# Expert-weight ring widened from 22 to 24 slots, with bias loads, row staging and accumulator start rearranged around it

A Trainium2 kernel in raw Bass, reviewed for correctness before it was run.

## The reference

~~~python
import jax
import jax.numpy as jnp
from jax import lax
import numpy as np
D_MODEL = 1024
BATCH = 1
SEQ = 256
DEPTH = 1
RET_HEADS = 4
RET_DK = 64
RET_DV = 128
RET_CHUNK = 128
RET_THETA = 10000.0
MOBA_HEADS = 8
MOBA_DH = 64
MOBA_BLOCK = 256
MOBA_TOPK = 3
MOBA_Q_CHUNK = 16
ROPE_THETA = 500000.0
ROPE_DIM = MOBA_DH // 4
RET_QK_W = RET_HEADS * RET_DK
RET_V_W = RET_HEADS * RET_DV
MOBA_W = MOBA_HEADS * MOBA_DH
D_MIX = RET_V_W + MOBA_W
D_IN = 2 * RET_QK_W + 2 * RET_V_W + 3 * MOBA_W
SPLITS = [int(v) for v in np.cumsum([RET_QK_W, RET_QK_W, RET_V_W, RET_V_W, MOBA_W, MOBA_W])]
N_EXPERTS = 32
TOP_K = 4
D_EXPERT = D_MODEL
SWIGLU_LIMIT = 7.0
SWIGLU_ALPHA = 1.702
MOE_BLOCK = 256
RMS_EPS = 1e-5
GN_EPS = 1e-6
NEG_INF = -1e30
kernel_name = "hybrid_retention_moba_moe_layer"
def rms_norm(x, w):
    xf = x.astype(jnp.float32)
    y = xf * lax.rsqrt(jnp.mean(xf * xf, axis=-1, keepdims=True) + RMS_EPS)
    return (y * w.astype(jnp.float32)).astype(x.dtype)
def rotary(x, pos, rot_dim, theta):
    half = rot_dim // 2
    inv_freq = theta ** (-2.0 * jnp.arange(half, dtype=jnp.float32) / rot_dim)
    ang = pos.astype(jnp.float32)[:, None] * inv_freq[None, :]
    cos = jnp.cos(ang)[None, :, None, :]
    sin = jnp.sin(ang)[None, :, None, :]
    xf = x.astype(jnp.float32)
    x1 = xf[..., :half]
    x2 = xf[..., half:rot_dim]
    out = jnp.concatenate([x1 * cos - x2 * sin, x1 * sin + x2 * cos, xf[..., rot_dim:]], axis=-1)
    return out.astype(x.dtype)
def retention(q, k, v):
    b, s, h, dk = q.shape
    dv = v.shape[-1]
    c = RET_CHUNK
    nc = s // c
    to_chunks = lambda t: t.reshape(b, nc, c, h, t.shape[-1]).transpose(0, 3, 1, 2, 4).astype(jnp.float32)
    qc = to_chunks(q)
    kc = to_chunks(k) * (dk ** -0.5)
    vc = to_chunks(v)
    log_g = jnp.log1p(-jnp.exp2(-5.0 - jnp.arange(h, dtype=jnp.float32)))
    idx = jnp.arange(c, dtype=jnp.float32)
    rel = idx[:, None] - idx[None, :]
    decay = jnp.where(rel >= 0, jnp.exp(log_g[:, None, None] * jnp.maximum(rel, 0.0)), 0.0)
    scores = jnp.einsum("bhcnd,bhcmd->bhcnm", qc, kc) * decay[:, None]
    inner = jnp.einsum("bhcnm,bhcme->bhcne", scores, vc)
    zeta = jnp.exp(log_g[:, None] * (c - 1.0 - idx))
    chunk_state = jnp.einsum("bhcmd,bhcme->bhcde", kc * zeta[:, None, :, None], vc)
    chunk_decay = jnp.exp(log_g * c)[:, None, None]
    def step(r, u):
        return chunk_decay * r + u, r
    _, r_prev = lax.scan(step, jnp.zeros((b, h, dk, dv), jnp.float32), chunk_state.transpose(2, 0, 1, 3, 4))
    r_prev = r_prev.transpose(1, 2, 0, 3, 4)
    xi = jnp.exp(log_g[:, None] * (idx + 1.0))
    cross = jnp.einsum("bhcnd,bhcde->bhcne", qc * xi[:, None, :, None], r_prev)
    return (inner + cross).transpose(0, 2, 3, 1, 4).reshape(b, s, h, dv)
def moba_attention(q, k, v):
    b, h, s, d = q.shape
    nb = -(-s // MOBA_BLOCK)
    sp = nb * MOBA_BLOCK
    pad = [(0, 0), (0, 0), (0, sp - s), (0, 0)]
    q = jnp.pad(q, pad)
    k = jnp.pad(k, pad)
    v = jnp.pad(v, pad)
    kb = k.reshape(b, h, nb, MOBA_BLOCK, d)
    vb = v.reshape(b, h, nb, MOBA_BLOCK, d)
    k_mean = jnp.mean(kb.astype(jnp.float32), axis=3)
    gate = jnp.einsum("bhsd,bhnd->bhsn", q.astype(jnp.float32), k_mean)
    q_blk = jnp.arange(sp) // MOBA_BLOCK
    fully_past = jnp.arange(nb)[None, :] < q_blk[:, None]
    gate = jnp.where(fully_past, gate, NEG_INF)
    k_sel = max(1, min(MOBA_TOPK, nb - 1))
    _, sel = lax.top_k(gate, k_sel)
    nq = sp // MOBA_Q_CHUNK
    qs = q.reshape(b, h, nq, MOBA_Q_CHUNK, d).transpose(2, 0, 1, 3, 4)
    sels = sel.reshape(b, h, nq, MOBA_Q_CHUNK, k_sel).transpose(2, 0, 1, 3, 4)
    gather = jax.vmap(jax.vmap(lambda blocks, ids: blocks[ids]))
    scale = d ** -0.5
    key_in_blk = jnp.arange(MOBA_BLOCK)
    slot_ids = jnp.arange(k_sel)
    def query_chunk(args):
        ci, q_c, sel_c = args
        q0 = ci * MOBA_Q_CHUNK
        blk = q0 // MOBA_BLOCK
        k_own = lax.dynamic_index_in_dim(kb, blk, axis=2, keepdims=False)
        v_own = lax.dynamic_index_in_dim(vb, blk, axis=2, keepdims=False)
        k_g = gather(kb, sel_c)
        v_g = gather(vb, sel_c)
        s_own = jnp.einsum("bhqd,bhld->bhql", q_c, k_own, preferred_element_type=jnp.float32) * scale
        q_in_blk = q0 % MOBA_BLOCK + jnp.arange(MOBA_Q_CHUNK)
        s_own = jnp.where(key_in_blk[None, :] <= q_in_blk[:, None], s_own, NEG_INF)
        s_sel = jnp.einsum("bhqd,bhqkld->bhqkl", q_c, k_g, preferred_element_type=jnp.float32) * scale
        s_sel = jnp.where((slot_ids < blk)[:, None], s_sel, NEG_INF)
        n_sel = k_sel * MOBA_BLOCK
        logits = jnp.concatenate([s_sel.reshape(b, h, MOBA_Q_CHUNK, n_sel), s_own], axis=-1)
        p = jax.nn.softmax(logits, axis=-1)
        p_sel = p[..., :n_sel].reshape(b, h, MOBA_Q_CHUNK, k_sel, MOBA_BLOCK).astype(v.dtype)
        p_own = p[..., n_sel:].astype(v.dtype)
        return (jnp.einsum("bhqkl,bhqkld->bhqd", p_sel, v_g, preferred_element_type=jnp.float32)
                + jnp.einsum("bhql,bhld->bhqd", p_own, v_own, preferred_element_type=jnp.float32))
    out = lax.map(query_chunk, (jnp.arange(nq), qs, sels))
    return out.transpose(1, 2, 0, 3, 4).reshape(b, h, sp, d)[:, :, :s]
def clamped_swiglu(u):
    gate, lin = jnp.split(u, 2, axis=-1)
    gate = jnp.minimum(gate, SWIGLU_LIMIT)
    lin = jnp.clip(lin, -SWIGLU_LIMIT, SWIGLU_LIMIT)
    return gate * jax.nn.sigmoid(SWIGLU_ALPHA * gate) * (lin + 1.0)
def moe_ffn(h, w_router, b_router, w1, b1, w2, b2):
    n, d = h.shape
    logits = jnp.dot(h, w_router, preferred_element_type=jnp.float32) + b_router.astype(jnp.float32)
    top_logit, top_e = lax.top_k(logits, TOP_K)
    gate = jax.nn.softmax(top_logit, axis=-1)
    n_pairs = n * TOP_K
    e_flat = top_e.reshape(n_pairs)
    order = jnp.argsort(e_flat).astype(jnp.int32)
    e_sorted = e_flat[order]
    counts = jnp.bincount(e_flat, length=N_EXPERTS).astype(jnp.int32)
    padded = (counts + MOE_BLOCK - 1) // MOE_BLOCK * MOE_BLOCK
    start = jnp.cumsum(counts) - counts
    pad_end = jnp.cumsum(padded)
    pad_start = pad_end - padded
    dest = pad_start[e_sorted] + jnp.arange(n_pairs, dtype=jnp.int32) - start[e_sorted]
    n_blocks = -(-n_pairs // MOE_BLOCK) + N_EXPERTS
    slot_pair = jnp.full((n_blocks * MOE_BLOCK,), n_pairs, dtype=jnp.int32).at[dest].set(order)
    slot_tok = slot_pair // TOP_K
    slot_gate = jnp.concatenate([gate.reshape(n_pairs), jnp.zeros((1,), gate.dtype)])[slot_pair]
    block_expert = jnp.minimum(
        jnp.searchsorted(pad_end, jnp.arange(n_blocks, dtype=jnp.int32) * MOE_BLOCK, side="right"),
        N_EXPERTS - 1)
    h_pad = jnp.concatenate([h, jnp.zeros((1, d), h.dtype)], axis=0)
    def expert_block(acc, xs):
        tok, g, e = xs
        u = jnp.dot(h_pad[tok], w1[e], preferred_element_type=jnp.float32) + b1[e]
        y = jnp.dot(clamped_swiglu(u).astype(h.dtype), w2[e], preferred_element_type=jnp.float32) + b2[e]
        return acc.at[tok].add(y * g[:, None]), None
    acc, _ = lax.scan(expert_block, jnp.zeros((n + 1, d), jnp.float32),
                      (slot_tok.reshape(n_blocks, MOE_BLOCK), slot_gate.reshape(n_blocks, MOE_BLOCK), block_expert))
    return acc[:n].astype(h.dtype)
def setup_inputs(seed: int = 0) -> dict:
    key = jax.random.key(seed)
    ks = jax.random.split(key, 13)
    f32 = jnp.float32
    nrm = lambda k, shape, scale: jax.random.normal(k, shape, f32) * scale
    return {
        "x": nrm(ks[0], (BATCH, SEQ, D_MODEL), 1.0),
        "norm1_w": 1.0 + nrm(ks[1], (DEPTH, D_MODEL), 0.02),
        "w_in": nrm(ks[2], (DEPTH, D_MODEL, D_IN), D_MODEL ** -0.5),
        "ret_norm_w": 1.0 + nrm(ks[3], (DEPTH, RET_V_W), 0.02),
        "w_out": nrm(ks[4], (DEPTH, D_MIX, D_MODEL), D_MIX ** -0.5),
        "norm2_w": 1.0 + nrm(ks[5], (DEPTH, D_MODEL), 0.02),
        "w_router": nrm(ks[6], (DEPTH, D_MODEL, N_EXPERTS), D_MODEL ** -0.5),
        "b_router": nrm(ks[7], (DEPTH, N_EXPERTS), 0.01),
        "w1": nrm(ks[8], (DEPTH, N_EXPERTS, D_MODEL, 2 * D_EXPERT), D_MODEL ** -0.5),
        "b1": nrm(ks[9], (DEPTH, N_EXPERTS, 2 * D_EXPERT), 0.01),
        "w2": nrm(ks[10], (DEPTH, N_EXPERTS, D_EXPERT, D_MODEL), D_EXPERT ** -0.5),
        "b2": nrm(ks[11], (DEPTH, N_EXPERTS, D_MODEL), 0.01),
        "final_norm_w": 1.0 + nrm(ks[12], (D_MODEL,), 0.02),
    }
def reference(x, norm1_w, w_in, ret_norm_w, w_out, norm2_w, w_router, b_router, w1, b1, w2, b2, final_norm_w):
    b, s, d = x.shape
    pos = jnp.arange(s)
    for i in range(DEPTH):
        h = rms_norm(x, norm1_w[i])
        proj = jnp.dot(h, w_in[i])
        rq, rk, rv, rg, mq, mk, mv = jnp.split(proj, SPLITS, axis=-1)
        rq = rotary(rq.reshape(b, s, RET_HEADS, RET_DK), pos, RET_DK, RET_THETA)
        rk = rotary(rk.reshape(b, s, RET_HEADS, RET_DK), pos, RET_DK, RET_THETA)
        ret = retention(rq, rk, rv.reshape(b, s, RET_HEADS, RET_DV))
        mu = jnp.mean(ret, axis=-1, keepdims=True)
        var = jnp.mean(jnp.square(ret - mu), axis=-1, keepdims=True)
        ret = ((ret - mu) * lax.rsqrt(var + GN_EPS)).reshape(b, s, RET_V_W) * ret_norm_w[i].astype(jnp.float32)
        ret = (jax.nn.silu(rg.astype(jnp.float32)) * ret).astype(x.dtype)
        mq = rotary(mq.reshape(b, s, MOBA_HEADS, MOBA_DH), pos, ROPE_DIM, ROPE_THETA).transpose(0, 2, 1, 3)
        mk = rotary(mk.reshape(b, s, MOBA_HEADS, MOBA_DH), pos, ROPE_DIM, ROPE_THETA).transpose(0, 2, 1, 3)
        mv = mv.reshape(b, s, MOBA_HEADS, MOBA_DH).transpose(0, 2, 1, 3)
        moba = moba_attention(mq, mk, mv).transpose(0, 2, 1, 3).reshape(b, s, MOBA_W).astype(x.dtype)
        x = x + jnp.dot(jnp.concatenate([ret, moba], axis=-1), w_out[i])
        h2 = rms_norm(x, norm2_w[i]).reshape(b * s, d)
        x = x + moe_ffn(h2, w_router[i], b_router[i], w1[i], b1[i], w2[i], b2[i]).reshape(b, s, d)
    return rms_norm(x, final_norm_w)
_drawn_inputs = setup_inputs
def setup_inputs(seed=0):
    import zlib
    import numpy as np
    out = dict(_drawn_inputs(seed))
    spreads = {}
    factors = {'b1': 8.0, 'b2': 8.0, 'final_norm_w': 2.884}
    for name, (base, spread) in spreads.items():
        noise = np.random.default_rng([zlib.crc32(name.encode()), seed]).standard_normal(out[name].shape)
        drawn = base * np.exp(spread * noise) if base else spread * noise
        out[name] = jnp.asarray(drawn.astype(out[name].dtype))
    for name, factor in factors.items():
        out[name] = (out[name] * factor).astype(out[name].dtype)
    return out
~~~

## The kernel before

This version passed the check below.

Parts that the change does not touch are left out, as marked.

~~~python
import concourse.bass as bass
from concourse import mybir
from contextlib import ExitStack
F32 = mybir.dt.float32
BF16 = mybir.dt.bfloat16
I32 = mybir.dt.int32
ALU = mybir.AluOpType
ACT = mybir.ActivationFunctionType
AX = mybir.AxisListType
P = 128
SEQ = 256
T = SEQ // P
D = 1024
C = D // P
RET_HEADS, RET_DK, RET_DV = 4, 64, 128
MOBA_HEADS, MOBA_DH, MOBA_ROPE = 8, 64, 16
D_IN = 3072
E = 32
TOPK = 4
F = 1024
SLOTS = 64
ROUNDS = SEQ // SLOTS
BANK = 512
LIMIT, ALPHA = 7.0, 1.702
RMS_EPS, GN_EPS = 1e-5, 1e-6
SLOTS_1M = 22
SLOT_COLS = 2048
PAIRS = SLOTS_1M // 2
WIN_COLS = SLOT_COLS // C
WIN_CHUNKS = D_IN // WIN_COLS
WOUT_CHUNKS = C // 2
HEAD_CHUNKS = WIN_CHUNKS + WOUT_CHUNKS
W1_CHUNKS = C // 2
W2_CHUNKS = C // 4
STEP_CHUNKS = W1_CHUNKS + W2_CHUNKS
ROUND_CHUNKS = E * STEP_CHUNKS
PEEL = 9
UNROLL = 11
ITERS = (E - PEEL - 1) // UNROLL
TURNS = UNROLL * STEP_CHUNKS // PAIRS
LAST = E - 1
assert PEEL + ITERS * UNROLL + 1 == E and TURNS * PAIRS == UNROLL * STEP_CHUNKS
SENTINEL = 3.0e38
LT_BANK, LOGIT_BANK = (3, 0), (1, 4)
WARM_TOPK, WARM_PLACE = 24, 16
WARM_X, WARM_WIN = 32, 48
RQ, RK, RV, RG, MQ, MK, MV = 0, 256, 512, 1024, 1536, 2048, 2560
CHUNK_COL = [MQ, MK, MQ + 256, MK + 256, MV, MV + 256, RQ, RK, RV, RV + 256, RG, RG + 256]
FIRST_ORDER = [0, 1, 2, 3, 4, 5, 10, 6, 8, 7, 9]
WOUT_ORDER = [2, 3, 0, 1]
KEPT_PARTS = [("ident", P), ("slot", 2 * SLOTS), ("row", E)]
HEAD_PARTS = [("before", P), ("causal", P), ("decay", RET_HEADS * SEQ), ("ret_cos", T * RET_DK), ("ret_sin", T * RET_DK),
              ("moba_cos", T * MOBA_ROPE), ("moba_sin", T * MOBA_ROPE)]
KEPT_COLS = sum(n for _, n in KEPT_PARTS)
HEAD_COLS = sum(n for _, n in HEAD_PARTS)
LATE_PARTS = [("wr", C * E), ("logits", T * (E + TOPK)), ("marked", T * (E + TOPK)), ("expl", T * E), ("brb", E)]
def col(e):
    return slice(e, e + 1) if isinstance(e, int) else bass.ds(e, 1)
def half_cols(half):
    return slice(half * BANK, (half + 1) * BANK)
def local_expert(i, j):
    return i * UNROLL + j
def step_chunks(j):
    return W1_CHUNKS if j == 0 else W2_CHUNKS if j == E else STEP_CHUNKS
# ... lines 65 to 74 left out
def layer_kernel(nc, x, norm1_w, w_in, ret_norm_w, w_out, norm2_w, w_router, b_router,
# ... lines 76 to 83 left out
    with ctx:
        def sb(name, shape, dt=F32):
            return ctx.enter_context(nc.sbuf_tensor(name, shape, dt))
        def sem(name):
            return ctx.enter_context(nc.semaphore(name))
        ctx.enter_context(nc.allow_non_contiguous_dma(reason="norm weights, one element per partition and tile"))
        PS = ctx.enter_context(nc.psum_tensor("PS", [P, 8 * BANK], F32))
        def bank(b, n=1):
            return PS[:, b * BANK:(b + n) * BANK]
        ring = sb("ring", [P, SLOTS_1M, SLOT_COLS])
        cst = sb("cst", [P, KEPT_COLS])
        resid = sb("resid", [P, T, D])
        work = sb("work", [P, 12 * SEQ + 4 * 3 * P])
        nat_flat = ring[:, HEAD_CHUNKS:HEAD_CHUNKS + 3, :].rearrange("p s n -> p (s n)")
        nat = nat_flat.rearrange("p (t n) -> p t n", t=T)
        mixT = ring[:, HEAD_CHUNKS + 3, :].rearrange("p (c n) -> p c n", c=C)
        hT = ring[:, HEAD_CHUNKS + 4, :].rearrange("p (t c n) -> p t c n", t=T, c=C)
        head_cst = ring[:, HEAD_CHUNKS + 5, 0:HEAD_COLS]
        late = sb("late", [P, BANK])
        n1w = sb("n1w", [P, C])
        n2w = sb("n2w", [P, C])
        stat = sb("stat", [P, 64])
        gn_rstd = sb("gn_rstd", [P, T * RET_HEADS])
        top = sb("top", [P, T, 8])
        gates = sb("gates", [P, T, E])
        member = sb("member", [P, T, E], BF16)
        before_w = sb("before_w", [P, P], BF16)
        ones_w = sb("ones_w", [P, P], BF16)
# ... lines 112 to 132 left out
        bn = c_at["expl"][:, 0:T * RET_HEADS * 6].rearrange("p (g s) -> p g s", s=6)
        gn = c_at["expl"][:, T * RET_HEADS * 6:T * RET_HEADS * 8].rearrange("p (g s) -> p g s", s=2)
        resid_v = resid[:, :, :].rearrange("p t (q i s) -> p t q s i", q=C // 2, s=2)
        def x_cols(t, c):
            return resid_v[:, t, c // 2, c % 2, :]
        decay = c_at["decay"].rearrange("p (h n) -> p h n", h=RET_HEADS)
        slot_id = c_at["slot"]
        row_id = c_at["row"]
        ret_cos = c_at["ret_cos"].rearrange("p (t d) -> p t d", t=T)
        ret_sin = c_at["ret_sin"].rearrange("p (t d) -> p t d", t=T)
        moba_cos = c_at["moba_cos"].rearrange("p (t d) -> p t d", t=T)
        moba_sin = c_at["moba_sin"].rearrange("p (t d) -> p t d", t=T)
        qkT = work[:, 0:12 * SEQ].rearrange("p (i n) -> p i n", n=SEQ)
        prob = work[:, 3072:3840].rearrange("p (s n) -> p s n", s=2)
        probT = work[:, 3840:4608].rearrange("p (s n) -> p s n", s=2)
        decayed = prob
        retw = nat[:, 0, MQ:MQ + 512]
        ret = nat[:, :, RQ:RQ + 512]
        h2T = work[:, 0:2048].rearrange("p (t c n) -> p t c n", t=T, c=C)
        lT = work[:, 3072:3328].rearrange("p (t n) -> p t n", t=T)
        b1_sb = work[0:2 * E, 3328:4352]
        b2_sb = work[2 * E:3 * E, 3328:4352]
        dump = work[:, 2048:2048 + D]
        dump_end = work[:, 1280:1280 + D]
        fnw = ring[:, 2 * (ROUND_CHUNKS % PAIRS), 0:D]
        gh = work[:, 0:512].rearrange("p (c s) -> p c s", c=C)
        pick = work[:, 512:640].rearrange("p (t s) -> p t s", t=T)
        pickg = work[:, 640:896].rearrange("p (t s) -> p t s", t=T)
        putb = work[:, 896:1152]
        bsel = work[0:2 * E, 1152:1216]
        g_sb = work[:, 1280:1792]
        a_sb = work[:, 1792:2304]
        s_sb = work[:, 2304:2816]
        aT = work[:, 2816:3328].rearrange("p (c n) -> p c n", c=4)
        gx = late[:, :]
        y_sb = late[:, :]
        scr = sb("scr", [P, 256])
        gsig = nat[:, :, MK:MK + 512]
        gatesT = scr[2 * E:3 * E, 0:SEQ]
        head_full = [sem(f"head_full{s}") for s in range(HEAD_CHUNKS)]
        pair_full = [sem(f"pair_full{d}") for d in range(PAIRS)]
        chunk_used = sem("chunk_used")
        x_in = [sem(f"x_in{t}") for t in range(T)]
        cst_in = sem("cst_in")
        ident_in = sem("ident_in")
        n1w_in = sem("n1w_in")
        small_in = sem("small_in")
        fnw_in = sem("fnw_in")
        warm_w_ready = sem("warm_w_ready")
        warm = sem("warm")
        retw_in = sem("retw_in")
        late_in = sem("late_in")
        out_done = sem("out_done")
        sumsq_ready = sem("sumsq_ready")
        var_ready = sem("var_ready")
        std_ready = sem("std_ready")
        rstd_ready = sem("rstd_ready")
        xT_done = sem("xT_done")
        hT_ready = sem("hT_ready")
        nat_ready = sem("nat_ready")
        roped = sem("roped")
        qkT_done = sem("qkT_done")
        qkT_ready = sem("qkT_ready")
        score_done = sem("score_done")
# ... lines 197 to 268 left out
        def _(sp):
            for t in range(T):
                sp.dma_start(resid[:, t, :], x_v[:, t, :]).then_inc(x_in[t], 16)
            for j, col in enumerate(CHUNK_COL):
                dst = ring[:, j, :].rearrange("p (c n) -> p c n", c=C)
                sp.dma_start(dst, win_v[:, :, col:col + WIN_COLS]).then_inc(head_full[j], 16)
            for j, pair in enumerate(WOUT_ORDER):
                s = WIN_CHUNKS + j
                dst = ring[:, s, :].rearrange("p (c n) -> p c n", c=2)
                sp.dma_start(dst, wout_v[:, 2 * pair:2 * pair + 2, :]).then_inc(head_full[s], 16)
            def load(r, i, j, k):
                e, d = local_expert(i, j), pair_of(j, k)
                dst = ring[:, 2 * d:2 * d + 2, :].rearrange("p a n -> p (a n)")
                if j < E and k < W1_CHUNKS:
                    sp.dma_start(dst, w1_v[e, k, :, :]).then_inc(pair_full[d], 16)
                else:
                    sp.dma_start(dst, w2_v[e - 1, down_chunk(j, k), :, :]).then_inc(pair_full[d], 16)
            for g in FIRST_ORDER:
                if g == 10:
                    sp.wait_ge(decayed_ready, RET_HEADS)
                    sp.wait_ge(chunk_used, WIN_CHUNKS)
                elif g == 8:
                    sp.wait_ge(retT_done, 2)
                else:
                    sp.wait_ge(chunk_used, min(2 * g + 2, HEAD_CHUNKS))
                if g < W1_CHUNKS:
                    load(0, 0, 0, g)
                else:
                    load(0, 0, 1 + (g - W1_CHUNKS) // STEP_CHUNKS, (g - W1_CHUNKS) % STEP_CHUNKS)
            def step_loads(r, i, j):
                for k in range(step_chunks(j)):
                    g = place_in_stream(j, k)
                    if g < PAIRS:
                        if isinstance(r, int):
                            continue
                        sp.wait_ge(chunk_used, r * ROUND_CHUNKS + HEAD_CHUNKS)
                    else:
                        sp.wait_ge(chunk_used, r * ROUND_CHUNKS + i * (UNROLL * STEP_CHUNKS)
                                   + (HEAD_CHUNKS + g - PAIRS + 1))
                    load(r, i, j, k)
            run_experts(sp, step_loads, 0)
            sp.wait_ge(most_ready, 1)
            most_v = sp.value_load(most_i[0:1, 0:1], min_val=0, max_val=SEQ)
            with sp.If(most_v > SLOTS):
                with sp.Fori(1, ROUNDS) as r:
                    run_experts(sp, step_loads, r)
                sp.wait_ge(chunk_used, ROUNDS * ROUND_CHUNKS + HEAD_CHUNKS)
            sp.wait_ge(chunk_used, ROUND_CHUNKS + HEAD_CHUNKS - PAIRS + 1)
            sp.dma_start(fnw, final_norm_w.rearrange("(a n) -> a n", a=1).broadcast_to([P, D])).then_inc(fnw_in, 16)
            for k in range(2 * T):
                t, cols = k // 2, half_cols(k % 2)
                sp.wait_ge(out_ready, k + 1)
                sp.dma_start(out_v[:, t, cols], resid[:, t, cols]).then_inc(out_done, 16)
            sp.wait_ge(out_done, 16 * 2 * T)
        @block.gpsimd
        def _(pool):
            pool.wait_ge(qkT_done, 4)
            pool.dma_start(retw, ret_norm_w.broadcast_to([P, 512])).then_inc(retw_in, 16)
            pool.wait_ge(probT_ready, MOBA_HEADS)
            pool.wait_ge(pv_done, 4)
            pool.wait_ge(ret_done, RET_HEADS)
            for v in range(2):
                pool.dma_start(b1_sb[v * E:(v + 1) * E, :], b1[0, :, v * F:(v + 1) * F]).then_inc(late_in, 16)
            pool.dma_start(b2_sb, b2[0, :, :]).then_inc(late_in, 16)
            pool.wait_ge(late_in, 48)
        @block.scalar
        def _(act):
            act.dma_start(ident, consts[:, 0:P]).then_inc(ident_in, 16)
            act.dma_start(n1w[:, :], norm1_w.rearrange("l (c p) -> p (l c)", p=P)).then_inc(n1w_in, 16)
            act.dma_start(head_cst, consts[:, KEPT_COLS:]).then_inc(cst_in, 16)
            act.dma_start(cst[:, P:], consts[:, P:KEPT_COLS]).then_inc(small_in, 16)
            for q in range(C // 2):
                act.dma_start(n2w[:, 2 * q:2 * q + 2], norm2_w[0, 2 * q * P:2 * (q + 1) * P]
                              .rearrange("(p s) -> p s", s=2)).then_inc(small_in, 16)
            act.dma_start(brb, b_router.broadcast_to([P, E])).then_inc(small_in, 16)
            act.dma_start(wr.rearrange("p (q s) n -> p q (s n)", s=2),
                          w_router.rearrange("l (q p s) n -> p (l q) (s n)", p=P, s=2)).then_inc(small_in, 16)
            act.wait_ge(warm, 1)
            nc.scalar.activation(stat[:, 63:64], stat[:, 62:63], ACT.Sqrt)
            for t in range(T):
                act.wait_ge(x_in[t], 16)
                if t:
                    act.wait_ge(sumsq_ready, t)
                nc.scalar.activation(work[:, 0:D], resid[:, t, :], ACT.Square, scale=1.0 / 32.0,
                                     accum_out=stat[:, t:t + 1]).then_inc(sumsq_ready, 1)
            act.wait_ge(var_ready, 1)
            nc.scalar.activation(stat[:, 4:6], stat[:, 2:4], ACT.Sqrt).then_inc(std_ready, 1)
            def take_proj(j):
                act.wait_ge(chunk_used, j + 1)
                c0 = CHUNK_COL[j]
                for t in range(T):
                    ins = nc.scalar.activation(nat[:, t, c0:c0 + WIN_COLS],
                                               bank(4 + j % 2)[:, t * WIN_COLS:(t + 1) * WIN_COLS], ACT.Copy,
                                               scale=stat[:, 6 + t:7 + t])
                ins.then_inc(nat_ready, 1)
            def exps(g):
                for h in (2 * g, 2 * g + 1):
# ... lines 366 to 386 left out
            for t in range(T):
                nc.scalar.activation(gsig[:, t, :], nat[:, t, RG:RG + 512], ACT.Sigmoid).then_inc(siglu_ready, 1)
            act.wait_ge(gnvar_ready, 1)
            nc.scalar.activation(gn_rstd[:, :], gn_rstd[:, :], ACT.Sqrt).then_inc(gnstd_ready, 1)
# ... lines 391 to 395 left out
                                             ACT.Copy).then_inc(h2T0_ready, 1)
                act.wait_ge(x2_ready, t + 1)
                act.wait_ge(sumsq_ready, T + t)
                nc.scalar.activation(dump, resid[:, t, :], ACT.Square, scale=1.0 / 32.0,
                                     accum_out=stat[:, t:t + 1]).then_inc(sumsq_ready, 1)
                act.wait_ge(var_ready, 2 + t)
                nc.scalar.activation(stat[:, 4 + t:5 + t], stat[:, 2 + t:3 + t], ACT.Sqrt).then_inc(std_ready, 1)
            for t in range(T):
                act.wait_ge(top_ready, 1)
                nc.scalar.activation(expl[:, t, :], logits[:, t, 0:E], ACT.Exp,
                                     bias=stat[:, 20 + t:21 + t]).then_inc(topexp_ready, 1)
            def take_rows(n):
                act.wait_ge(rows_done, n)
                nc.scalar.activation(gx, bank(4), ACT.Copy).then_inc(rows_ready, 1)
            def expert_act(r, i, j):
                n = r * E + local_expert(i, j)
                if j < E:
                    act.wait_ge(gate_ready, n + 1)
                    nc.scalar.activation(s_sb, g_sb, ACT.Sigmoid, scale=ALPHA).then_inc(sig_ready, 1)
                if j < LAST:
                    take_rows(n + 1)
                if j > 0:
                    act.wait_ge(chunk_used, down_done(j, n))
                    nc.scalar.activation(y_sb, bank(5), ACT.Copy).then_inc(y_ready, 1)
                if j < E:
# ... lines 421 to 442 left out
        def _(dve):
            steps = [0]
            def link(ins):
                steps[0] += 1
                ins.then_inc(dve_step, 1)
                dve.wait_ge(dve_step, steps[0])
            nc.vector.memset(ones_w[:, :], 1.0).then_inc(warm_w_ready, 1)
# ... lines 450 to 454 left out
            for b in range(4):
                t, c0 = b // 2, 4 * (b % 2)
                dve.wait_ge(xT_done, b + 1)
                nc.vector.tensor_tensor(hT[:, t, c0:c0 + 4, :], bank(b).rearrange("p (c n) -> p c n", c=4),
                                        w_cols(n1w, c0), ALU.mult).then_inc(hT_ready, 1)
            dve.wait_ge(sumsq_ready, T)
            nc.vector.tensor_scalar(stat[:, 2:4], stat[:, 0:2], RMS_EPS, None, ALU.add).then_inc(var_ready, 1)
# ... lines 462 to 466 left out
            def rope(j):
# ... lines 468 to 475 left out
                for t in range(T):
# ... lines 477 to 485 left out
                    if t == 0:
                        link(ins)
                ins.then_inc(roped, 1)
            def take_qkT(i, tile):
                dve.wait_ge(qkT_done, i + 1)
                nc.vector.tensor_copy(qkT[:, tile:tile + 2, :],
                                      bank(6).rearrange("p (i n) -> p i n", i=2)).then_inc(qkT_ready, 1)
            def mask_max(g):
                for h in (2 * g, 2 * g + 1):
# ... lines 495 to 506 left out
                    nc.vector.tensor_scalar(stat[:, 8 + 2 * (h % 2):10 + 2 * (h % 2)], m, -MOBA_DH ** -0.5, None,
                                            ALU.mult).then_inc(negmax_ready, 1)
            def normalise(g):
                for h in (2 * g, 2 * g + 1):
# ... lines 511 to 516 left out
                    nc.vector.tensor_scalar(prob[:, h % 2, P:3 * P], prob[:, h % 2, P:3 * P], r[:, 1:2], None,
                                            ALU.mult).then_inc(prob_ready, 1)
            def take_probT(g):
                for h in (2 * g, 2 * g + 1):
                    dve.wait_ge(probT_done, h + 1)
                    nc.vector.tensor_copy(probT[:, h % 2, :], bank(2 if h % 2 == 0 else 7)[:, 0:3 * P]
                                          ).then_inc(probT_ready, 1)
            def take_pv(g):
                dve.wait_ge(pv_done, g + 1)
                nc.vector.tensor_copy(mixT[:, 4 + g, :], bank(3)[:, 0:SEQ]).then_inc(pv_taken, 1)
            rope(0)
            rope(1)
# ... lines 529 to 553 left out
            take_pv(3)
            for h in range(RET_HEADS):
                dve.wait_ge(rscore_done, h + 1)
                if h >= 2:
                    dve.wait_ge(ret_done, h - 1)
                s = bank(6 + h % 2)
                nc.vector.tensor_tensor(decayed[:, h % 2, 0:SEQ], s[:, 0:SEQ], decay[:, h, :], ALU.mult)
                nc.vector.tensor_tensor(decayed[:, h % 2, SEQ:SEQ + P], s[:, SEQ:SEQ + P], decay[:, h, 0:P],
                                        ALU.mult).then_inc(decayed_ready, 1)
            dve.wait_ge(retw_in, 16)
            dve.wait_ge(nat_ready, WIN_CHUNKS)
            dve.wait_ge(siglu_ready, T)
            for t in range(T):
                link(nc.vector.tensor_tensor(nat[:, t, RG:RG + 512], nat[:, t, RG:RG + 512], gsig[:, t, :], ALU.mult))
                link(nc.vector.tensor_tensor(nat[:, t, RG:RG + 512], nat[:, t, RG:RG + 512], retw, ALU.mult))
            dve.wait_ge(ret_done, RET_HEADS)
            for t in range(T):
                for h in range(RET_HEADS):
                    nc_in = bank(t)[:, h * RET_DV:(h + 1) * RET_DV]
                    ins = nc.vector.bn_stats(bn[:, t * RET_HEADS + h, :], nc_in)
            link(ins)
            for g in range(T * RET_HEADS):
                ins = nc.vector.bn_aggr(gn[:, g, :], bn[:, g, :])
            link(ins)
            nc.vector.tensor_scalar(gn_rstd[:, :], gn[:, :, 1], GN_EPS, None, ALU.add).then_inc(gnvar_ready, 1)
            dve.wait_ge(gnstd_ready, 1)
            link(nc.vector.reciprocal(gn_rstd[:, :], gn_rstd[:, :]))
            for t in range(T):
                for h in range(RET_HEADS):
# ... lines 583 to 587 left out
                nc.vector.tensor_tensor(ret[:, t, :], ret[:, t, :], nat[:, t, RG:RG + 512],
                                        ALU.mult).then_inc(ret_ready, 1)
            for i in range(2):
                dve.wait_ge(retT_done, i + 1)
# ... lines 592 to 594 left out
            nc.vector.tensor_tensor(wr, wr, n2w[:, :].unsqueeze(2).broadcast_to([P, C, E]),
                                    ALU.mult).then_inc(wr_ready, 1)
            def rms_var(t):
                dve.wait_ge(sumsq_ready, T + t + 1)
# ... lines 599 to 609 left out
            rms_reciprocal(0)
            dve.wait_ge(chunk_used, HEAD_CHUNKS)
            nc.vector.tensor_tensor(resid[:, 1, :], resid[:, 1, :], bank(6, 2), ALU.add).then_inc(x2_ready, 1)
            for b in range(2):
# ... lines 614 to 627 left out
            link(ins)
            nc.vector.tensor_scalar(stat[:, 20:22], top[:, :, 0], -1.0, None, ALU.mult).then_inc(top_ready, 1)
            dve.wait_ge(top_ready, 1)
            link(nc.vector.memset(top[:, :, TOPK:8], -SENTINEL))
# ... lines 632 to 641 left out
            def make_pick(e):
                for t in range(T):
                    ins = nc.vector.tensor_scalar(pick[:, t, :], slot_id[:, 0:SLOTS], place[:, t, col(e)],
                                                  stat[:, 6 + t:7 + t], ALU.is_equal, ALU.mult)
                ins.then_inc(pick_ready, 1)
            def make_pickg(e):
                for t in range(T):
                    ins = nc.vector.tensor_scalar(pickg[:, t, :], slot_id, place[:, t, col(e)], gates[:, t, col(e)],
                                                  ALU.is_equal, ALU.mult)
                ins.then_inc(pickg_ready, 1)
            def make_bsel(e):
                nc.vector.tensor_copy(bsel, row_id[0:2 * E, col(e)].broadcast_to([2 * E, SLOTS])
                                      ).then_inc(bsel_ready, 1)
            def take_gather(n):
                dve.wait_ge(gather_done, n)
                nc.vector.tensor_tensor(gh.rearrange("p (h c) s -> p h c s", h=2),
                                        bank(4).rearrange("p (c h s) -> p h c s", c=4, h=2),
                                        n2w[:, :].rearrange("p (h c) -> p h c", h=2).unsqueeze(3)
                                        .broadcast_to([P, 2, 4, SLOTS]), ALU.mult).then_inc(gh_ready, 1)
            def take_put(n):
                dve.wait_ge(put_done, n)
                nc.vector.tensor_copy(putb, bank(4)[:, 0:SEQ]).then_inc(put_ready, 1)
            def expert_dve(r, i, j):
                if j == E:
# ... lines 666 to 675 left out
                dve.wait_ge(chunk_used, up_done(j, n))
                nc.vector.tensor_scalar(g_sb, bank(0), LIMIT, None, ALU.min).then_inc(gate_ready, 1)
                nc.vector.tensor_scalar(a_sb, bank(1), LIMIT, -LIMIT, ALU.min, ALU.max).then_inc(lin_ready, 1)
                dve.wait_ge(gate_ready, n + 1)
                dve.wait_ge(lin_ready, n + 1)
                nc.vector.scalar_tensor_tensor(a_sb, a_sb, 1.0, g_sb, ALU.add, ALU.mult).then_inc(glin_ready, 1)
                dve.wait_ge(glin_ready, n + 1)
                dve.wait_ge(sig_ready, n + 1)
                nc.vector.tensor_tensor(a_sb, a_sb, s_sb, ALU.mult).then_inc(act_ready, 1)
                if j < LAST:
                    take_gather(n + 1)
# ... lines 687 to 708 left out
            dve.wait_ge(gatesT_done, 1)
            nc.vector.tensor_copy(gatesT, bank(7)[0:E, 0:SEQ]).then_inc(gatesT_ready, 1)
            run_experts(dve, expert_dve, 0)
            most_v = dve.value_load(most_i[0:1, 0:1], min_val=0, max_val=SEQ)
# ... lines 713 to 732 left out
            def final_norm(t, half):
                cols = half_cols(half)
                nc.vector.scalar_tensor_tensor(resid[:, t, cols], resid[:, t, cols], stat[:, 6 + t:7 + t],
                                               fnw[:, cols], ALU.mult, ALU.mult).then_inc(out_ready, 1)
            dve.wait_ge(pick_ready, E)
            for k in range(2 * T):
# ... lines 739 to 753 left out
        def _(pe):
# ... lines 755 to 781 left out
            def transpose_qk(i, j, nr):
# ... lines 783 to 785 left out
                for a in range(2):
                    for t in range(T):
                        last = nc.tensor.transpose(bank(6)[:, a * SEQ + t * P:a * SEQ + (t + 1) * P],
                                                   nat[:, t, CHUNK_COL[j] + a * P:CHUNK_COL[j] + (a + 1) * P], ident)
                last.then_inc(qkT_done, 1)
            def scores(g):
                pair = (2 * g, 2 * g + 1)
# ... lines 793 to 798 left out
                for h in pair:
                    q, k = qkT[rows[h % 2], 4 + h // 2, :], qkT[rows[h % 2], 8 + h // 2, :]
                    mm(bank(h % 2)[:, P:3 * P], q[:, P:SEQ], k, start=True, stop=True).then_inc(score_done, 1)
            def transpose_prob(g):
                for h in (2 * g, 2 * g + 1):
# ... lines 804 to 808 left out
            def prob_v(g):
                pe.wait_ge(nat_ready, 6)
                if g:
                    pe.wait_ge(pv_taken, g)
                pe.wait_ge(probT_ready, 2 * g + 2)
                for a, b, key, block, first, end in ((0, P, 0, 0, True, True), (P, SEQ, 0, 1, True, False),
                                                     (P, SEQ, 1, 2, False, True)):
                    for h in (2 * g, 2 * g + 1):
                        v = nat[:, key, MV + h * MOBA_DH:MV + (h + 1) * MOBA_DH]
                        last = mm(bank(3)[64 * (h % 2):64 * (h % 2) + 64, a:b], v,
                                  probT[:, h % 2, block * P:(block + 1) * P], start=first, stop=end)
                last.then_inc(pv_done, 1)
            def ret_scores(g):
                if g:
# ... lines 823 to 826 left out
                for h in (2 * g, 2 * g + 1):
                    r = slice(64 * (h % 2), 64 * (h % 2) + 64)
                    mm(bank(6 + h % 2)[:, SEQ:SEQ + P], qkT[r, 2 + h // 2, P:SEQ], qkT[r, h // 2, P:SEQ],
                       start=True, stop=True).then_inc(rscore_done, 1)
            def ret_v(h):
                pe.wait_ge(decayed_ready, h + 1)
# ... lines 833 to 836 left out
                mm(bank(1)[:, cols], decayed[:, h % 2, 2 * P:3 * P], v[:, 1, :], start=False,
                   stop=True).then_inc(ret_done, 1)
            project(0)
            project(1)
# ... lines 841 to 868 left out
            pe.wait_ge(qkT_ready, 6)
            pe.wait_ge(probT_ready, MOBA_HEADS)
            ret_scores(0)
            project(11)
            pe.wait_ge(masked, MOBA_HEADS)
            ret_v(0)
            ret_v(1)
# ... lines 876 to 930 left out
            for t in range(T):
                pe.wait_ge(lT_ready, t + 1)
                mm(bank(LOGIT_BANK[t])[:, 0:E], lT[:, t, :], row_id, start=True, stop=True).then_inc(logits_done, 1)
            keep_warm(WARM_TOPK)
            pe.wait_ge(member_ready, 1)
# ... lines 936 to 938 left out
            mm(bank(2)[:, 2 * E:3 * E], ones_w[:, :], member[:, 0, :], start=True, stop=False)
            mm(bank(2)[:, 2 * E:3 * E], ones_w[:, :], member[:, 1, :], start=False, stop=True).then_inc(prefix_done, 1)
            keep_warm(WARM_PLACE)
            def put_transposes(n):
# ... lines 943 to 957 left out
            def bias(n):
                pe.wait_ge(bsel_ready, n + 1)
                for v in range(2):
                    for half in range(2):
                        last = mm(bank(v)[64 * half:64 * half + 64, :], bsel[v * E:(v + 1) * E, :],
                                  b1_sb[v * E:(v + 1) * E, half * BANK:(half + 1) * BANK], start=True, stop=False)
                last.then_inc(bias_done, 1)
            def turn_rows(n):
                pe.wait_ge(rows_ready, n)
                gx_v = gx.rearrange("p (q i s) -> p q s i", q=2, s=2)
                for c in range(4):
                    last = nc.tensor.transpose(bank(4)[:, c * P:(c + 1) * P], gx_v[:, c // 2, c % 2, :], ident)
                last.then_inc(gather_done, 1)
            def combine(n):
                for t in range(T):
                    for half in range(2):
                        rows = slice(64 * half, 64 * half + 64)
                        last = mm(bank(2 + 4 * t + half), putb[rows, t * P:(t + 1) * P], y_sb[rows, :],
                                  start=False, stop=False, skip_group_check=True)
                        last.then_inc(combined, 1)
            def up(r, i, j, first):
                for q in range(W1_CHUNKS):
                    d = pair_of(j, q)
                    pe.wait_ge(pair_full[d], pair_count(r, i, j, q))
                    if first and q == W1_CHUNKS // 2:
                        pe.wait_ge(gh_ready, 1)
                        transpose_gates()
                    for c in (2 * q, 2 * q + 1):
                        for v in range(2):
                            for half in range(2):
                                last = mm(bank(v)[64 * half:64 * half + 64, :], gh[:, c, :],
                                          ring[:, 2 * d + c % 2, v * F + half * BANK:v * F + (half + 1) * BANK],
                                          start=False, stop=(c == C - 1))
                    last.then_inc(chunk_used, 1)
# ... lines 992 to 1002 left out
            def expert_pe(r, i, j):
                n = r * E + local_expert(i, j)
                first = isinstance(r, int) and j == 0
                if j == E:
# ... lines 1007 to 1011 left out
                    return
                if first:
                    pe.wait_ge(gh0_ready, 1)
                else:
                    pe.wait_ge(gh_ready, n + 1)
                up(r, i, j, first)
                if j > 0:
                    pe.wait_ge(put_ready, n)
                if j < LAST:
                    gather_rows(n + 1)
                    pe.wait_ge(lin_ready, n + 1)
                    bias(n + 1)
                    turn_rows(n + 1)
                if first:
                    start_accumulators()
                if j > 0:
                    pe.wait_ge(actT_ready, n)
                    down(r, i, j)
                pe.wait_ge(act_ready, n + 1)
                if j > 0:
                    pe.wait_ge(y_ready, n)
                a_v = a_sb.rearrange("p (i s) -> p s i", s=4)
                for c in range(4):
                    last = nc.tensor.transpose(bank(5)[:, c * P:(c + 1) * P], a_v[:, c, :], ident)
                last.then_inc(actT_done, 1)
                if j > 0:
                    combine(n)
                if j < LAST:
                    pe.wait_ge(gh_ready, n + 2)
                put_transposes(n + 1)
            def transpose_gates():
                pe.wait_ge(most_ready, 1)
                for t in range(T):
                    last = nc.tensor.transpose(bank(7)[0:E, t * P:(t + 1) * P], gates[:, t, 0:E], ident)
                last.then_inc(gatesT_done, 1)
            def start_accumulators():
                pe.wait_ge(gatesT_ready, 1)
                for t in range(T):
                    for half in range(2):
                        mm(bank(2 + 4 * t + half), gatesT[:, t * P:(t + 1) * P], b2_sb[:, half * BANK:(half + 1) * BANK],
                           start=True, stop=False, skip_group_check=True)
            pe.wait_ge(pick_ready, 1)
            for half in range(2):
                for c in range(4):
                    last = gather_tile(bank(4 + half)[:, c * SLOTS:(c + 1) * SLOTS], 4 * half + c)
                last.then_inc(gather0_done, 1)
            pe.wait_ge(late_in, 48)
            bias(0)
            run_experts(pe, expert_pe, 0)
            most_v = pe.value_load(most_i[0:1, 0:1], min_val=0, max_val=SEQ)
            with pe.If(most_v > SLOTS):
                with pe.Fori(1, ROUNDS) as r:
                    pe.wait_ge(put_ready, r * E)
# ... lines 1065 to 1069 left out
def constants():
# ... lines 1071 to 1081 left out
    part["slot"] = np.tile(np.arange(SLOTS), (P, 2))
    part["row"] = p[:, None] % E == np.arange(E)[None, :]
    for name, dim, theta in (("ret", RET_DK, 10000.0), ("moba", MOBA_ROPE, 500000.0)):
        half = dim // 2
        inv = f(theta) ** (f(-2.0) * np.arange(half, dtype=f) / f(dim))
        ang = np.arange(SEQ, dtype=f)[:, None] * inv[None, :].astype(f)
        cos, sin = np.cos(ang), np.sin(ang)
        for which, tab in (("cos", np.concatenate([cos, cos], 1)), ("sin", np.concatenate([-sin, sin], 1))):
            part[f"{name}_{which}"] = tab.reshape(T, P, dim).transpose(1, 0, 2).reshape(P, -1)
    return np.concatenate([part[n].astype(f) for n, _ in KEPT_PARTS + HEAD_PARTS], axis=1)
_INS = ["x", "norm1_w", "w_in", "ret_norm_w", "w_out", "norm2_w", "w_router", "b_router",
        "w1", "b1", "w2", "b2", "final_norm_w"]
def kernel(**inputs):
    import numpy as np
    import concourse.bacc as bacc
    from concourse.bass_utils import run_bass_kernel_spmd
    nc = bacc.Bacc("TRN2", target_bir_lowering=False, num_devices=1)
    arrays, args = {}, []
    for name, a in [(n, inputs[n]) for n in _INS] + [("consts", constants())]:
        a = np.ascontiguousarray(a)
        arrays[f"in_{name}"] = a
        args.append(nc.dram_tensor(f"in_{name}", a.shape, mybir.dt.from_np(a.dtype), kind="ExternalInput").ap())
    args.append(nc.dram_tensor("out_0", (1, SEQ, D), F32, kind="ExternalOutput").ap())
    layer_kernel(nc, *args)
    r = run_bass_kernel_spmd(nc, [arrays], core_ids=[0])
    return r.results[0]["out_0"]
~~~

## The change

The change gives the expert-weight ring one more 2 MiB pair so that SP can prefetch further ahead. The room comes from shrinking the software-DMA scratch, moving the GpSimd DMAs to the hardware queues, and placing `probT` and `retw` in a ring slot that is still free during the head. Gathered rows are staged in `g_sb` instead of sharing `late` with `y_sb`, so PE can run the down projection before `turn_rows`. The first `combine` now starts the output accumulators, and the down bias is added at step 3, off the critical path of step 0.

~~~diff
--- before.py
+++ after.py
@@ -22,9 +22,9 @@
 ROUNDS = SEQ // SLOTS
 BANK = 512
 LIMIT, ALPHA = 7.0, 1.702
 RMS_EPS, GN_EPS = 1e-5, 1e-6
-SLOTS_1M = 22
+SLOTS_1M = 24
 SLOT_COLS = 2048
 PAIRS = SLOTS_1M // 2
 WIN_COLS = SLOT_COLS // C
 WIN_CHUNKS = D_IN // WIN_COLS
@@ -33,21 +33,23 @@
 W1_CHUNKS = C // 2
 W2_CHUNKS = C // 4
 STEP_CHUNKS = W1_CHUNKS + W2_CHUNKS
 ROUND_CHUNKS = E * STEP_CHUNKS
-PEEL = 9
-UNROLL = 11
+PEEL = 7
+UNROLL = 12
 ITERS = (E - PEEL - 1) // UNROLL
 TURNS = UNROLL * STEP_CHUNKS // PAIRS
 LAST = E - 1
+BIAS_STEP = 3
 assert PEEL + ITERS * UNROLL + 1 == E and TURNS * PAIRS == UNROLL * STEP_CHUNKS
 SENTINEL = 3.0e38
 LT_BANK, LOGIT_BANK = (3, 0), (1, 4)
 WARM_TOPK, WARM_PLACE = 24, 16
 WARM_X, WARM_WIN = 32, 48
+DGE_SCRATCH = 1024
 RQ, RK, RV, RG, MQ, MK, MV = 0, 256, 512, 1024, 1536, 2048, 2560
 CHUNK_COL = [MQ, MK, MQ + 256, MK + 256, MV, MV + 256, RQ, RK, RV, RV + 256, RG, RG + 256]
-FIRST_ORDER = [0, 1, 2, 3, 4, 5, 10, 6, 8, 7, 9]
+FIRST_ORDER = [0, 1, 2, 3, 4, 5, 10, 11, 6, 8, 7, 9]
 WOUT_ORDER = [2, 3, 0, 1]
 KEPT_PARTS = [("ident", P), ("slot", 2 * SLOTS), ("row", E)]
 HEAD_PARTS = [("before", P), ("causal", P), ("decay", RET_HEADS * SEQ), ("ret_cos", T * RET_DK), ("ret_sin", T * RET_DK),
               ("moba_cos", T * MOBA_ROPE), ("moba_sin", T * MOBA_ROPE)]
@@ -92,9 +94,9 @@
             return PS[:, b * BANK:(b + n) * BANK]
         ring = sb("ring", [P, SLOTS_1M, SLOT_COLS])
         cst = sb("cst", [P, KEPT_COLS])
         resid = sb("resid", [P, T, D])
-        work = sb("work", [P, 12 * SEQ + 4 * 3 * P])
+        work = sb("work", [P, 12 * SEQ + 5 * SEQ])
         nat_flat = ring[:, HEAD_CHUNKS:HEAD_CHUNKS + 3, :].rearrange("p s n -> p (s n)")
         nat = nat_flat.rearrange("p (t n) -> p t n", t=T)
         mixT = ring[:, HEAD_CHUNKS + 3, :].rearrange("p (c n) -> p c n", c=C)
         hT = ring[:, HEAD_CHUNKS + 4, :].rearrange("p (t c n) -> p t c n", t=T, c=C)
@@ -143,11 +145,11 @@
         moba_cos = c_at["moba_cos"].rearrange("p (t d) -> p t d", t=T)
         moba_sin = c_at["moba_sin"].rearrange("p (t d) -> p t d", t=T)
         qkT = work[:, 0:12 * SEQ].rearrange("p (i n) -> p i n", n=SEQ)
         prob = work[:, 3072:3840].rearrange("p (s n) -> p s n", s=2)
-        probT = work[:, 3840:4608].rearrange("p (s n) -> p s n", s=2)
+        probT = ring[:, HEAD_CHUNKS + 6, 0:768].rearrange("p (s n) -> p s n", s=2)
         decayed = prob
-        retw = nat[:, 0, MQ:MQ + 512]
+        retw = ring[:, HEAD_CHUNKS + 6, 768:1280]
         ret = nat[:, :, RQ:RQ + 512]
         h2T = work[:, 0:2048].rearrange("p (t c n) -> p t c n", t=T, c=C)
         lT = work[:, 3072:3328].rearrange("p (t n) -> p t n", t=T)
         b1_sb = work[0:2 * E, 3328:4352]
@@ -163,9 +165,9 @@
         g_sb = work[:, 1280:1792]
         a_sb = work[:, 1792:2304]
         s_sb = work[:, 2304:2816]
         aT = work[:, 2816:3328].rearrange("p (c n) -> p c n", c=4)
-        gx = late[:, :]
+        gx = g_sb
         y_sb = late[:, :]
         scr = sb("scr", [P, 256])
         gsig = nat[:, :, MK:MK + 512]
         gatesT = scr[2 * E:3 * E, 0:SEQ]
@@ -180,8 +182,9 @@
         fnw_in = sem("fnw_in")
         warm_w_ready = sem("warm_w_ready")
         warm = sem("warm")
         retw_in = sem("retw_in")
+        gated = sem("gated")
         late_in = sem("late_in")
         out_done = sem("out_done")
         sumsq_ready = sem("sumsq_ready")
         var_ready = sem("var_ready")
@@ -286,8 +289,16 @@
             for g in FIRST_ORDER:
                 if g == 10:
                     sp.wait_ge(decayed_ready, RET_HEADS)
                     sp.wait_ge(chunk_used, WIN_CHUNKS)
+                elif g == 11:
+                    sp.wait_ge(probT_ready, MOBA_HEADS)
+                    sp.wait_ge(pv_done, 4)
+                    sp.wait_ge(ret_done, RET_HEADS)
+                    for v in range(2):
+                        sp.dma_start(b1_sb[v * E:(v + 1) * E, :], b1[0, :, v * F:(v + 1) * F]).then_inc(late_in, 16)
+                    sp.dma_start(b2_sb, b2[0, :, :]).then_inc(late_in, 16)
+                    sp.wait_ge(gated, T)
                 elif g == 8:
                     sp.wait_ge(retT_done, 2)
                 else:
                     sp.wait_ge(chunk_used, min(2 * g + 2, HEAD_CHUNKS))
@@ -319,19 +330,8 @@
                 t, cols = k // 2, half_cols(k % 2)
                 sp.wait_ge(out_ready, k + 1)
                 sp.dma_start(out_v[:, t, cols], resid[:, t, cols]).then_inc(out_done, 16)
             sp.wait_ge(out_done, 16 * 2 * T)
-        @block.gpsimd
-        def _(pool):
-            pool.wait_ge(qkT_done, 4)
-            pool.dma_start(retw, ret_norm_w.broadcast_to([P, 512])).then_inc(retw_in, 16)
-            pool.wait_ge(probT_ready, MOBA_HEADS)
-            pool.wait_ge(pv_done, 4)
-            pool.wait_ge(ret_done, RET_HEADS)
-            for v in range(2):
-                pool.dma_start(b1_sb[v * E:(v + 1) * E, :], b1[0, :, v * F:(v + 1) * F]).then_inc(late_in, 16)
-            pool.dma_start(b2_sb, b2[0, :, :]).then_inc(late_in, 16)
-            pool.wait_ge(late_in, 48)
         @block.scalar
         def _(act):
             act.dma_start(ident, consts[:, 0:P]).then_inc(ident_in, 16)
             act.dma_start(n1w[:, :], norm1_w.rearrange("l (c p) -> p (l c)", p=P)).then_inc(n1w_in, 16)
@@ -339,8 +339,9 @@
             act.dma_start(cst[:, P:], consts[:, P:KEPT_COLS]).then_inc(small_in, 16)
             for q in range(C // 2):
                 act.dma_start(n2w[:, 2 * q:2 * q + 2], norm2_w[0, 2 * q * P:2 * (q + 1) * P]
                               .rearrange("(p s) -> p s", s=2)).then_inc(small_in, 16)
+            act.dma_start(retw, ret_norm_w.broadcast_to([P, 512])).then_inc(retw_in, 16)
             act.dma_start(brb, b_router.broadcast_to([P, E])).then_inc(small_in, 16)
             act.dma_start(wr.rearrange("p (q s) n -> p q (s n)", s=2),
                           w_router.rearrange("l (q p s) n -> p (l q) (s n)", p=P, s=2)).then_inc(small_in, 16)
             act.wait_ge(warm, 1)
@@ -404,8 +405,9 @@
                 act.wait_ge(top_ready, 1)
                 nc.scalar.activation(expl[:, t, :], logits[:, t, 0:E], ACT.Exp,
                                      bias=stat[:, 20 + t:21 + t]).then_inc(topexp_ready, 1)
             def take_rows(n):
+                act.wait_ge(glin_ready, n)
                 act.wait_ge(rows_done, n)
                 nc.scalar.activation(gx, bank(4), ACT.Copy).then_inc(rows_ready, 1)
             def expert_act(r, i, j):
                 n = r * E + local_expert(i, j)
@@ -564,9 +566,11 @@
             dve.wait_ge(nat_ready, WIN_CHUNKS)
             dve.wait_ge(siglu_ready, T)
             for t in range(T):
                 link(nc.vector.tensor_tensor(nat[:, t, RG:RG + 512], nat[:, t, RG:RG + 512], gsig[:, t, :], ALU.mult))
-                link(nc.vector.tensor_tensor(nat[:, t, RG:RG + 512], nat[:, t, RG:RG + 512], retw, ALU.mult))
+                ins = nc.vector.tensor_tensor(nat[:, t, RG:RG + 512], nat[:, t, RG:RG + 512], retw, ALU.mult)
+                ins.then_inc(gated, 1)
+            dve.wait_ge(gated, T)
             dve.wait_ge(ret_done, RET_HEADS)
             for t in range(T):
                 for h in range(RET_HEADS):
                     nc_in = bank(t)[:, h * RET_DV:(h + 1) * RET_DV]
@@ -967,14 +971,14 @@
                 gx_v = gx.rearrange("p (q i s) -> p q s i", q=2, s=2)
                 for c in range(4):
                     last = nc.tensor.transpose(bank(4)[:, c * P:(c + 1) * P], gx_v[:, c // 2, c % 2, :], ident)
                 last.then_inc(gather_done, 1)
-            def combine(n):
+            def combine(n, start=False):
                 for t in range(T):
                     for half in range(2):
                         rows = slice(64 * half, 64 * half + 64)
                         last = mm(bank(2 + 4 * t + half), putb[rows, t * P:(t + 1) * P], y_sb[rows, :],
-                                  start=False, stop=False, skip_group_check=True)
+                                  start=start, stop=False, skip_group_check=True)
                         last.then_inc(combined, 1)
             def up(r, i, j, first):
                 for q in range(W1_CHUNKS):
                     d = pair_of(j, q)
@@ -1020,37 +1024,40 @@
                 if j < LAST:
                     gather_rows(n + 1)
                     pe.wait_ge(lin_ready, n + 1)
                     bias(n + 1)
-                    turn_rows(n + 1)
-                if first:
-                    start_accumulators()
                 if j > 0:
                     pe.wait_ge(actT_ready, n)
                     down(r, i, j)
+                if j < LAST:
+                    turn_rows(n + 1)
                 pe.wait_ge(act_ready, n + 1)
                 if j > 0:
                     pe.wait_ge(y_ready, n)
                 a_v = a_sb.rearrange("p (i s) -> p s i", s=4)
                 for c in range(4):
                     last = nc.tensor.transpose(bank(5)[:, c * P:(c + 1) * P], a_v[:, c, :], ident)
                 last.then_inc(actT_done, 1)
                 if j > 0:
-                    combine(n)
+                    if isinstance(r, int) and j == 1:
+                        pe.wait_ge(gatesT_ready, 1)
+                    combine(n, isinstance(r, int) and j == 1)
+                if isinstance(r, int) and j == BIAS_STEP:
+                    add_down_bias()
                 if j < LAST:
                     pe.wait_ge(gh_ready, n + 2)
                 put_transposes(n + 1)
             def transpose_gates():
                 pe.wait_ge(most_ready, 1)
                 for t in range(T):
                     last = nc.tensor.transpose(bank(7)[0:E, t * P:(t + 1) * P], gates[:, t, 0:E], ident)
                 last.then_inc(gatesT_done, 1)
-            def start_accumulators():
+            def add_down_bias():
                 pe.wait_ge(gatesT_ready, 1)
                 for t in range(T):
                     for half in range(2):
                         mm(bank(2 + 4 * t + half), gatesT[:, t * P:(t + 1) * P], b2_sb[:, half * BANK:(half + 1) * BANK],
-                           start=True, stop=False, skip_group_check=True)
+                           start=False, stop=False, skip_group_check=True)
             pe.wait_ge(pick_ready, 1)
             for half in range(2):
                 for c in range(4):
                     last = gather_tile(bank(4 + half)[:, c * SLOTS:(c + 1) * SLOTS], 4 * half + c)
@@ -1094,9 +1101,9 @@
 def kernel(**inputs):
     import numpy as np
     import concourse.bacc as bacc
     from concourse.bass_utils import run_bass_kernel_spmd
-    nc = bacc.Bacc("TRN2", target_bir_lowering=False, num_devices=1)
+    nc = bacc.Bacc("TRN2", target_bir_lowering=False, num_devices=1, dynamic_dma_scratch_size=DGE_SCRATCH)
     arrays, args = {}, []
     for name, a in [(n, inputs[n]) for n in _INS] + [("consts", constants())]:
         a = np.ascontiguousarray(a)
         arrays[f"in_{name}"] = a
~~~

## The check

The check is the build for the chip, then a run in the instruction-level simulator with its race detector on. The run must end, and the outputs must be finite and agree with the reference within bounds. The ways it can end:

A. it passes
B. a data race: two accesses to the same memory (SBUF, PSUM or DRAM) that nothing orders, a PSUM bank conflict among them
C. a semaphore race: a wait that different increments can meet, or an increment or clear that is not ordered with a wait and can change what the wait sees
D. deadlock or hang: instructions wait on each other for ever, whether the build finds the cycle, the simulator stops, or the run times out
E. NaN or inf turns up in an output or on the way
F. wrong values: finite, but they differ from the reference by more than the check allows
G. a read of memory that was never written or still holds another tile's data, or an access out of bounds
H. the build refuses the kernel: no space, an operand or instruction that the hardware rules do not allow, or a check of the builder such as low-precision accumulation
I. the chip stops the program with an error

## The review, before the run

**SBUF space.** Two more slots cost 2 × 2048 × 4 = 16384 B per partition. `work` shrinks from 4608 to 4352 columns, which frees 1024 B. The scratch, if its default is the usual 16 KiB, frees 15360 B. The sum is exactly 16384 B, so the slack is what it was. The highest visible `work` view, `b1_sb`/`b2_sb`, ends at 4352. No DMA from GpSimd is left to need the scratch. A builder minimum on `dynamic_dma_scratch_size` is a small risk.

**Ring arithmetic.** `PAIRS` = 12, 7 + 2·12 + 1 = 32, and `TURNS` = 72/12 = 6, so both asserts hold. Position g waits for 16 + g − 12 + 1 uses, which is the release of g − 12. `fnw` falls in pair 0 (192 % 12), last used by position 180. That release is count 197, and the wait is 192 + 16 − 12 + 1 = 197.

**Pair 11 (slots 22 and 23).** `probT` takes columns 0:768 and `retw` 768:1280 of slot 22.
- DVE's writes and PE's reads of `probT` are closed by `probT_ready` 8 and `pv_done` 4.
- The `retw` DMA is closed by DVE's `retw_in` wait, and its two reads by `gated` 2.
- None of these signals depends on a load that SP issues later, so SP cannot block itself.

**b1/b2 on SP.** Columns 3328:4352 overlap only `prob`/`decayed`. `ret_done` 4 covers the last PE read. `late_in` still totals 48, which PE awaits.

**`gated` replacing `link`.** The two multiplies touch different t. `dve.wait_ge(gated, T)` precedes the later reads of the RG columns.

**Accumulators.** Each of banks 2, 3, 6 and 7 gets one matmul per `combine`, covering 128 × 512. So `start=True` at j == 1 initialises the whole bank. Bank 7 still held the gate transposes, and `pe.wait_ge(gatesT_ready, 1)` orders DVE's copy first. `add_down_bias` runs once, with `start=False`, at j == 3. That step is inside the peel of 7 and after the first `combine`. `b2_sb` is not overwritten by any visible view. `gatesT` in `scr` must now live until step 3, and no visible expert step writes `scr`. Only the summation order changes.

**PE order.** ACT's `take_rows(n+1)` needs `rows_done` (before `down`) and `glin_ready`, which DVE gives without ACT. The y copy needs `down`, and `turn_rows` needs only `rows_ready`. DVE signals `act_ready` before it blocks in `take_gather`. No cycle appears. Bank 4 is rewritten only after ACT's copy out of it, while ACT reads bank 5.

**`gx = g_sb`, the place of least trust.** At step n:
- DVE writes `g_sb`.
- ACT's Sigmoid and DVE's `scalar_tensor_tensor` read it.
- ACT's Copy overwrites it, and PE transposes it.

DVE's read is ordered by the new `act.wait_ge(glin_ready, n)`, called with n+1 against n+1 increments. DVE's next write follows PE's `turn_rows` through `gather_done` and `up_done`.

ACT's own Sigmoid read against ACT's Copy write has no semaphore. `glin_ready` does not imply `sig_ready`, and neither does `rows_done`. This is a write after a read on one strictly in-order engine, whose stream reads the first operand before the second instruction writes. The Trainium skill's Vector-engine page shows stale data for a same-engine read after a write, which is the other direction. Yet `if t == 0: link(ins)` in `rope` looks like a guard for just such a reuse of `scr`, so a strict detector could object.

**Later rounds.** `take_rows(r*E)`, if the omitted code calls it so, would see `glin_ready` = r·32, which is enough. `combine` and the bias step test `isinstance(r, int)`, so neither restarts.

Every suspicion but the ACT reuse is closed by a wait or a count, and in-order reading most likely closes that one.

A 0.66, B 0.19, C 0.01, D 0.03, E 0.01, F 0.03, G 0.02, H 0.04, I 0.01

Forecast: A.

## The result

The version failed with a data race.

~~~text
RaceCondition: Single-core race (core 0)
WRITE(work) without proper synchronization with prior op READ(work) which is Activation instruction #67, but this WRITE is only synchronized with Activation instructions through #66.
Prior Instruction I-1713 : ACT Activation wait:S[gate_ready]>=1 out=[dt.float32@work_set+2304:[[4352, 128], [1, 512]]] in=[dt.float32@work_set+1280:[[4352, 128], [1, 512]], 0, 1.702, 0] func=ActivationFunctionType.Sigmoid  update:S[sig_ready]++1
Current Instruction I-1716 : ACT Activation wait:S[rows_done]>=1 out=[dt.float32@work_set+1280:[[4352, 128], [1, 512]]] in=[dt.float32@PS_set+2048:[[4096, 128], [1, 512]], 0, 1, 0] func=ActivationFunctionType.Copy  update:S[rows_ready]++1
~~~

## The repair

A later version passed the same check. Against the failing version:

~~~diff
--- before.py
+++ after.py
@@ -400,18 +400,19 @@
                 nc.scalar.activation(dump, resid[:, t, :], ACT.Square, scale=1.0 / 32.0,
                                      accum_out=stat[:, t:t + 1]).then_inc(sumsq_ready, 1)
                 act.wait_ge(var_ready, 2 + t)
                 nc.scalar.activation(stat[:, 4 + t:5 + t], stat[:, 2 + t:3 + t], ACT.Sqrt).then_inc(std_ready, 1)
             for t in range(T):
                 act.wait_ge(top_ready, 1)
                 nc.scalar.activation(expl[:, t, :], logits[:, t, 0:E], ACT.Exp,
                                      bias=stat[:, 20 + t:21 + t]).then_inc(topexp_ready, 1)
             def take_rows(n):
+                act.wait_ge(sig_ready, n)
                 act.wait_ge(glin_ready, n)
                 act.wait_ge(rows_done, n)
                 nc.scalar.activation(gx, bank(4), ACT.Copy).then_inc(rows_ready, 1)
             def expert_act(r, i, j):
                 n = r * E + local_expert(i, j)
                 if j < E:
                     act.wait_ge(gate_ready, n + 1)
                     nc.scalar.activation(s_sb, g_sb, ACT.Sigmoid, scale=ALPHA).then_inc(sig_ready, 1)
                 if j < LAST:
~~~

## Why

**The fault.** The change sets `gx = g_sb`, so ACT's row copy now lands in `work[:, 1280:1792]`. ACT itself has just read those columns. In `expert_act` the order is `nc.scalar.activation(s_sb, g_sb, ACT.Sigmoid, scale=ALPHA).then_inc(sig_ready, 1)`, then `take_rows(n + 1)`, which issues `nc.scalar.activation(gx, bank(4), ACT.Copy)`. The Sigmoid reads `g_sb` and the Copy overwrites it. This is a write after a read on one engine.

The tool message names this pair. I-1713 waits for `gate_ready` >= 1, and the code waits for `n + 1`, so n = 0, the first expert step. Its input is `work` at offset 1280. I-1716 waits for `rows_done` >= 1, so it is `take_rows(1)` in the same step. It writes `work` at 1280 from PSUM offset 2048, which is bank 4 (4 × 512).

**Why no wait covers it.** `take_rows` waits for two counts.
- `glin_ready` comes from DVE's `scalar_tensor_tensor`. Before that instruction DVE waits for `chunk_used`, `gate_ready` and `lin_ready`. Its `dve.wait_ge(sig_ready, n + 1)` stands after `glin_ready` has been raised, so `glin_ready` says nothing about the same step's Sigmoid.
- `rows_done` is awaited as the sign that bank 4 holds gathered rows. The message shows that it carries no knowledge of the Sigmoid either.

The write was therefore known to follow Activations only through #66, while the Sigmoid is #67. The detector did not accept ACT's issue order as proof that the earlier read had finished.

Before the change `gx` was `late[:, :]`, so the Copy did not touch `g_sb`. The next writer of `g_sb` was DVE, which had already waited for `sig_ready` in the same step.

The new `act.wait_ge(glin_ready, n)` covers the other reader of `g_sb`, the `scalar_tensor_tensor` on DVE. The second reader, on ACT itself, was left without a wait. The same lines run in every step with `j < LAST`, so the gap is in each of them; the run stopped at the first.

**The repair.** It is one line, `act.wait_ge(sig_ready, n)` at the head of `take_rows`. Called with n + 1, it waits for the (n + 1)th Sigmoid to complete, and that is the Sigmoid issued just above it. The semaphore sits on the reading instruction, so its completion is what the Copy now waits for.

This supplies a real order and does not merely quiet the checker. It cannot deadlock there, because the awaited Sigmoid stands earlier in ACT's own stream and needs only `gate_ready`. The repair touches nothing else. The wider ring, the loads moved to SP, the `gated` count, the accumulator start and the later bias all stayed as they were, and the repaired version passed.

**Not settled.** What Activation #66 is cannot be read from the printed lines. No run shows whether the Copy ever overwrote a value before the Sigmoid had read it.

## On a chip

Harm on a chip is unproven, and probably unlikely. The Trainium skill's page "ScalarE: Activation LUTs" measures back-to-back ACTIVATEs overlapping by about 93 ns, so the Copy may start before the Sigmoid has finished, but the PSUM page calls ScalarE's queue strictly first-in first-out, and no page measures a write after a read on ScalarE. If the write did overtake the read, the Sigmoid would see gathered rows in place of gate values, and the result would be silently wrong.

## The review in hindsight

The review found the exact pair and wrote that "ACT's own Sigmoid read against ACT's Copy write has no semaphore". It also stated that neither `glin_ready` nor `rows_done` implies `sig_ready`. It then chose A with B at 0.19, because "in-order reading most likely closes that one". That step took in-order issue for ordering that the race detector accepts, and no printed line of code supported it.

The printed code pointed the other way. ACT executes `act.wait_ge(sumsq_ready, t)` between two Square activations that both write `work[:, 0:D]`, and in the printed lines only ACT raises `sumsq_ready`. DVE waits for its own `gate_ready` and `lin_ready` before using what it wrote. These are waits of an engine on itself. They guard a write after a write and a read after a write, not a write after a read, so they are a sign that this kernel does not rely on program order within ACT or DVE, not a proof.

The review noticed one such sign, `if t == 0: link(ins)` in `rope`, and gave it too little weight. With the missing wait already found, B was the better forecast. Its other closures, on the ring, the scratch and the accumulators, fit the repaired version's pass.

## What to carry to other kernels

When a buffer is aliased onto another, list every reader and writer of the old contents, including the engine that will do the new write, and find a completion wait or an explicit drain for each one. In this run the race detector did not count ScalarE's program order as ordering a write after a read in SBUF. A wait on a semaphore that another engine raises covers a reader only if that increment is itself ordered after the reader's completion. Where a kernel already makes ACT or DVE wait on their own semaphores, let new code that reuses a buffer on those engines do the same, unless a wait through another engine or an explicit drain already orders the pair.
